# Hybrid attention, retention and memory block with a 32-expert MoE layer

A Trainium2 kernel in Tile, and a series of changes to it. Each change is traced through the code, then its result is given.

The kernel runs one block over 256 tokens: dilated attention and retention, then attention over a memory, then a top-4 mixture of 32 experts taken as 16 pairs. Weights stream from HBM through the 8 KiB slots of `p8`, with `live` and `reserve` bounding how far `pump` reads ahead, while working tiles rotate through the 4 KiB slots of `p4`. Each expert pair gathers its tokens by one-hot matmuls, runs gate, up and down projections in PSUM tiles of `mm`, and `scatter` adds the result into `y` during the next pair's gate projection, or at the end for the last pair. TensorE does matmuls and transposes, ScalarE and VectorE empty PSUM, and waits are derived from the tiles each instruction reads and writes. Most of the code stands inside `tc.manual_schedule()`, and a loop in `extra` afterwards handles experts with more than `CAP` tokens.

## The inputs

The reference program's inputs, by name, type and shape:

~~~text
x: float32 [1, 256, 1024]
mem: float32 [1, 256, 1024]
w_in: float32 [1, 1024, 3584]
ret_norm_g: float32 [1, 8, 64]
w_out: float32 [1, 1024, 1024]
ln1_g: float32 [1, 1024]
ln1_b: float32 [1, 1024]
mem_wq: float32 [1, 1024, 1024]
mem_wk: float32 [1, 1024, 1024]
mem_wv: float32 [1, 1024, 1024]
mem_wo: float32 [1, 1024, 1024]
ln2_g: float32 [1, 1024]
ln2_b: float32 [1, 1024]
router_w: float32 [1, 1024, 32]
router_b: float32 [1, 32]
w_gate: float32 [1, 32, 1024, 1024]
b_gate: float32 [1, 32, 1024]
w_up: float32 [1, 32, 1024, 1024]
b_up: float32 [1, 32, 1024]
w_down: float32 [1, 32, 1024, 1024]
b_down: float32 [1, 32, 1024]
ln3_g: float32 [1, 1024]
ln3_b: float32 [1, 1024]
~~~

## The kernel

This version passes the check below. Parts that the changes do not touch are left out, as marked.

~~~python
from contextlib import ExitStack
import numpy as np
import concourse.bass as bass
import concourse.tile as tile
from concourse import mybir
from concourse.masks import make_identity
F32 = mybir.dt.float32
F32R = mybir.dt.float32r
BF16 = mybir.dt.bfloat16
I32 = mybir.dt.int32
U32 = mybir.dt.uint32
AF = mybir.ActivationFunctionType
ALU = mybir.AluOpType
AX = mybir.AxisListType
PSUM = bass.MemoryType.PSUM
P = 128
S = 256
D = 1024
NE = 32
NPAIR = NE // 2
CAP = 64
KC = D // P
N8 = 22
N4 = 6
AHEAD = 3
NLOOP = 4
SHIFT = 10000
WARM0 = 9
EPS = 1e-5
ALPHA = 2.0 ** 0.25
LIMIT = 7.0
SWI = 1.702
QA, KA, VA, QR, KR, VR, GR = range(7)
def host_consts():
    def rope(theta, half):
        inv = (1.0 / (np.float32(theta) ** (np.arange(half, dtype=np.float32) / np.float32(half)))).astype(np.float32)
        ang = np.arange(S, dtype=np.float32)[:, None] * inv[None, :]
        c, s = np.cos(ang).astype(np.float32), np.sin(ang).astype(np.float32)
        return np.concatenate([c, -s, s], axis=1)
# ... lines 40 to 56 left out
def bcast_row(ap, n):
    return bass.AP(tensor=ap.tensor, offset=ap.offset, ap=[[0, P], [1, n]])
def hybrid_block(tc, I, out, dbg=None):
    with ExitStack() as ctx:
        _body(tc, tc.nc, ctx, I, out, dbg or {})
def _body(tc, nc, ctx, I, out, dbg):
    const = ctx.enter_context(tc.tile_pool(name="const", bufs=1))
    p8 = ctx.enter_context(tc.tile_pool(name="p8", bufs=N8))
    p4 = ctx.enter_context(tc.tile_pool(name="p4", bufs=N4))
    sm = ctx.enter_context(tc.tile_pool(name="sm", bufs=2))
    mm = ctx.enter_context(tc.tile_pool(name="mm", bufs=3, space=PSUM))
    tr = ctx.enter_context(tc.tile_pool(name="tr", bufs=2, space=PSUM))
    manual = ExitStack()
    manual.enter_context(tc.manual_schedule())
    live = [0]
    reserve = [0]
    def tile8(shape, dt=F32, weight=False):
        live[0] += 1
        assert live[0] <= N8, live
        if not weight and reserve[0]:
            reserve[0] -= 1
        return p8.tile([P] + shape, dt, name="t8", tag="t8")
    def free8(n=1, keep=0):
        live[0] -= n
        reserve[0] += keep
    def tile4(shape, dt=F32):
        return p4.tile([P] + shape, dt, name="t4", tag="t4")
    def mm_tile():
        return mm.tile([P, 1024], F32, name="mm", tag="mm")
    def tr_tile():
        return tr.tile([P, 512], F32, name="tr", tag="tr")
    def tr4():
        return tr_tile().rearrange("p (c s) -> p c s", c=4)
    def dump(name, ap):
        if name in dbg:
            nc.gpsimd.dma_start(out=dbg[name], in_=ap)
    def split(h, l, src):
        nc.scalar.copy(out=h, in_=src)
        nc.vector.tensor_sub(out=l, in0=src, in1=h.bitcast(F32))
    tok = [slice(0, P), slice(P, S)]
    half = [slice(0, 512), slice(512, 1024)]
    chunks = []
    def block_view(w, c0):
        return w.rearrange("(k p) d -> p k d", p=P)[:, :, c0:c0 + 512]
    def add_block(w, c0, halves=(0, 1)):
        for i in halves:
            chunks.append(block_view(w, c0)[:, 4 * i:4 * i + 4, :])
    w_in = I["w_in"][0]
    blocks = []
    for j in (QA, KA, QR, KR, VA, VR, GR):
        add_block(w_in, 512 * j)
# ... lines 108 to 119 left out
    NPRE = len(chunks)
    def rows(n, e, kk):
        return I[n][0, e].rearrange("(k p) d -> p k d", p=P)[:, 2 * kk:2 * kk + 2, :]
    for pr in range(NPAIR):
        for n in ("w_gate", "w_up", "w_down"):
            for kk in range(4):
                for e in range(2):
                    chunks.append(rows(n, 2 * pr + e, kk))
    del chunks[-16:]
    def add_cols(n, c0, cn, *parts):
        for ks in parts:
            vs = [I[n][0, NE - 2 + e].rearrange("(k p) d -> p k d", p=P)[:, ks[0]:ks[-1], c0:c0 + cn] for e in range(2)]
            chunks.extend([(vs, [(a - ks[0], b - ks[0]) for a, b in zip(ks, ks[1:])]), None])
    for c in range(2):
        add_cols("w_up", 512 * c, 512, (0, 4), (4, 8))
# ... lines 135 to 138 left out
    def load_next():
        src = chunks[len(wt)]
        if isinstance(src, tuple):
            ts = [tile8(list(v.shape[1:]), weight=True) for v in src[0]]
            wt.extend(ts)
            for k0, k1 in src[1]:
                for t, v in zip(ts, src[0]):
                    nc.sync.dma_start(out=t[:, k0:k1, :], in_=v[:, k0:k1, :])
            return
        t = tile8(list(src.shape[1:]), weight=True)
        wt.append(t)
        nc.sync.dma_start(out=t, in_=src)
    def pump(upto=None):
        while len(wt) < len(chunks) and live[0] + reserve[0] + isinstance(chunks[len(wt)], tuple) < N8 and (upto is None or len(wt) < upto):
            load_next()
    nsplit = [0]
    ready = {}
    def do_split(weight=True):
        n = nsplit[0]
        nsplit[0] += 1
# ... lines 159 to 161 left out
        while len(wt) <= c:
            load_next()
        w = tile8([2, 2, 512], F32R, weight=weight)
        split(w[:, 0], w[:, 1], wt[c][:, 2 * j:2 * j + 2, :])
        if j == 1:
            free8()
# ... lines 168 to 170 left out
    def step(keep=False):
        n = used[0]
        used[0] += 1
        if not keep:
            free8(kept[0])
            kept[0] = 0
        kept[0] += 1
        while nsplit[0] <= n + AHEAD:
            do_split(not keep)
        pump()
        return ready.pop(n)
    at = {}
    def when(n, *fs):
        at.setdefault(n, []).extend(fs)
    def run_at(n):
        for f in at.pop(n, ()):
            f()
    def mm3(ps, lh, ll, rh, rl, start, stop):
        nc.tensor.matmul(ps, lh, rh, start=start, stop=False)
        nc.tensor.matmul(ps, lh, rl, start=False, stop=False)
        nc.tensor.matmul(ps, ll, rh, start=False, stop=stop)
    def nat_step(ps, a, w, k0, ts=(0, 1)):
        for t in ts:
            for k in range(2):
                kk = k0 + k
                mm3(ps[:, t, :], a[0][:, kk, tok[t]], a[1][:, kk, tok[t]], w[0][:, k, :], w[1][:, k, :],
                    kk == 0, kk == KC - 1)
    def t_step(ps, a, w, k0):
        for k in range(2):
            kk = k0 + k
            for c in range(4):
                cs = slice(c * P, (c + 1) * P)
                mm3(ps[:, c, :], w[0][:, k, cs], w[1][:, k, cs], a[0][:, kk, :], a[1][:, kk, :],
                    kk == 0 and c % 2 == 0, kk == KC - 1 and c % 2 == 1)
    def block(kind, a):
        ps = mm_tile()
        ps = ps.rearrange("p (t d) -> p t d", t=2) if kind is nat_step else ps.rearrange("p (c s) -> p c s", c=4)
        for i in range(4):
            kind(ps, a, step(), 2 * i)
            run_at(used[0] - 1)
        return ps
    x_raw = tile8([KC, S])
    xs = (tile8([KC, S], F32R), tile8([KC, S], F32R))
    decay = tile8([8, S])
    att = tile4([1008])
    js = [slice(2 * j, 2 * j + 2) for j in range(4)]
    w_first = [tile8([4, 512], weight=True) for _ in range(2)]
    wt.extend(w_first)
    def load_x(k):
        nc.sync.dma_start(out=x_raw[:, k, :], in_=I["xT"][:, k, :])
    def load_w(c, k):
        nc.sync.dma_start(out=w_first[c][:, k, :], in_=chunks[c][:, k, :])
    def split_x(k, h=nc.scalar.copy):
        h(out=xs[0][:, k, :], in_=x_raw[:, k, :])
        nc.vector.tensor_sub(out=xs[1][:, k, :], in0=x_raw[:, k, :], in1=xs[0][:, k, :].bitcast(F32))
    for k in (slice(0, 1), slice(1, 2), js[1]):
        load_x(k)
        load_w(0, k)
# ... lines 229 to 231 left out
    ones = const.tile([P, P], BF16, name="ones")
    nc.vector.memset(ones, 1.0)
    def warm(n):
        pt = tr4()
        for i in range(n):
            nc.tensor.matmul(pt, ones, ones[:, None, :].to_broadcast([P, 4, P]), start=(i == 0), stop=(i == n - 1))
    warm(WARM0)
    load_next()
    nc.sync.dma_start(out=att[:, 0:496], in_=I["c_att"])
    nc.sync.dma_start(out=att[:, 496:1008], in_=bcast_row(I["ret_norm_g"], 512))
    reserve[0] = 7
    pump()
    nc.sync.dma_start(out=decay, in_=I["c_decay"])
    rot = att[:, 0:240].rearrange("p (t d) -> p t d", t=2)
    mask = att[:, 240:496]
    retg = att[:, 496:1008]
    ident = const.tile([P, P], F32, name="ident")
    make_identity(nc, ident)
    half_neg = const.tile([P, 8], F32, name="half_neg")
# ... lines 251 to 264 left out
    def rsqrt_eps(o, var, n):
        nc.vector.tensor_scalar_add(out=o, in0=var, scalar1=EPS)
        nc.gpsimd.tensor_tensor(out=o, in0=o, in1=half_neg[:, :n], op=ALU.pow)
    T = {}
    def rotate(ps, dst, t, c0, hf, add):
        n = 2 * hf
        c = rot[:, t, c0:c0 + hf]
# ... lines 272 to 285 left out
    def rotated(name, dil):
        ps = T.pop("ps")
        T[name] = tile4([2, 512])
        for t in range(2):
            if dil:
                nc.scalar.copy(out=T[name][:, t, :], in_=ps[:, t, :])
                rotate(ps[:, t, :], T[name][:, t, :], t, 0, 8, nc.vector)
            else:
                rotate(ps[:, t, :], T[name][:, t, :], t, 24, 32, nc.gpsimd)
    def to_t(name, o, i):
        if o not in T:
            T[o] = tile8([2, 4, S])
        for t in range(2):
            pt = tr4()
            for c in range(4):
                nc.tensor.transpose(pt[:, c, :], T[name][:, t, c * P:(c + 1) * P], ident)
            nc.scalar.copy(out=T[o][:, i, :, tok[t]], in_=pt)
    def dil_scores(t, g):
# ... lines 304 to 311 left out
        st = sm.tile([P, 12], F32, name="st", tag="st", bufs=3)
# ... lines 313 to 317 left out
    def dil_exp(t, g):
        s, st = T["s", t, g]
        for i in range(4):
            nc.scalar.activation(out=s[:, i, :], in_=s[:, i, :], func=AF.Exp, bias=st[:, i:i + 1],
                                 accum_out=st[:, 4 + i:5 + i])
    def dil_norm(t, g):
        s, st = T["s", t, g]
        nc.vector.reciprocal(out=st[:, 8:12], in_=st[:, 4:8])
        nc.vector.tensor_tensor(out=s, in0=s, in1=st[:, 8:12].unsqueeze(2).to_broadcast([P, 4, P * (t + 1)]),
                                op=ALU.mult)
    def dil_t(t, g):
        if ("pT", g) not in T:
            T["pT", g] = tile8([4, 384])
        s, st = T["s", t, g]
        for kt in range(t + 1):
            pt = tr4()
            for i in range(4):
                nc.tensor.transpose(pt[:, i, :], s[:, i, kt * P:(kt + 1) * P], ident)
            c0 = (t if kt == 0 else 2) * P
            nc.scalar.copy(out=T["pT", g][:, :, c0:c0 + P], in_=pt)
    def ret_scores(g):
        sT = T["sT", g] = tile8([4, 384])
        qk = T["qk_r"]
        p0 = mm_tile().rearrange("p (h k) -> p h k", h=4)
        p1 = tr4()
        r = slice(g * 64, g * 64 + 64)
        for i in range(4):
            nc.tensor.matmul(p0[:, i, :], qk[r, 1, i, 0:P], qk[r, 0, i, :], start=(i % 2 == 0), stop=(i % 2 == 1))
        for i in range(4):
            nc.tensor.matmul(p1[:, i, :], qk[r, 1, i, P:S], qk[r, 0, i, P:S], start=(i == 0), stop=(i == 3))
        nc.vector.tensor_tensor(out=sT[:, :, 0:S], in0=p0, in1=decay[:, g::2, :], op=ALU.mult)
        nc.vector.tensor_tensor(out=sT[:, :, S:384], in0=p1, in1=decay[:, g::2, 0:P], op=ALU.mult)
    def values(i):
        if i == 0:
            T["v"] = tile8([2, 2, 512])
        nc.scalar.copy(out=T["v"][:, i], in_=T.pop("ps"))
# ... lines 354 to 369 left out
    def ret_out(t):
# ... lines 371 to 382 left out
        st = sm.tile([P, 24], F32, name="rst", tag="rst")
# ... lines 384 to 388 left out
    def ret_var(t):
        r1, st = T["r", t]
        r2 = tile4([8, 64])
        nc.scalar.activation(out=r2, in_=r1, func=AF.Square)
        nc.vector.tensor_reduce(out=st[:, 8:16], in_=r2, axis=AX.X, op=ALU.add)
        nc.vector.tensor_scalar_mul(out=st[:, 8:16], in0=st[:, 8:16], scalar1=1.0 / 64)
        rsqrt_eps(st[:, 16:24], st[:, 8:16], 8)
    def ret_scale(t):
        r1, st = T["r", t]
        nc.vector.tensor_tensor(out=r1, in0=r1, in1=st[:, 16:24].unsqueeze(2).to_broadcast([P, 8, 64]),
                                op=ALU.mult)
        r1f = r1.rearrange("p h d -> p (h d)")
        nc.gpsimd.tensor_tensor(out=r1f, in0=r1f, in1=retg, op=ALU.mult)
    def gates():
        gps = T.pop("ps")
        gr = T["gr"] = tile4([2, 512])
        nc.scalar.activation(out=gr, in_=gps, func=AF.Sigmoid)
        nc.vector.tensor_tensor(out=gr, in0=gr, in1=gps, op=ALU.mult)
    def ret_gate(t):
        r1f = T["r", t][0].rearrange("p h d -> p (h d)")
        nc.vector.tensor_tensor(out=r1f, in0=r1f, in1=T["gr"][:, t, :], op=ALU.mult)
    def ret_t(t):
        r1f = T["r", t][0].rearrange("p h d -> p (h d)")
        mix = T["mix"]
        pt = tr4()
        for c in range(4):
            nc.tensor.transpose(pt[:, c, :], r1f[:, c * P:(c + 1) * P], ident)
        split(mix[0][:, 4:8, tok[t]], mix[1][:, 4:8, tok[t]], pt)
# ... lines 417 to 447 left out
    def ln_params(i):
        g, b = tile4([D]), tile4([D])
        for t, n in ((g, "g"), (b, "b")):
            nc.sync.dma_start(out=t, in_=bcast_row(I[f"ln{i}_{n}"], D))
        return g, b
    ms = (tile8([KC, S], F32R), tile8([KC, S], F32R))
    reserve[0] += 1
    def split_m(j):
        nc.scalar.copy(out=ms[0][:, js[j], :], in_=m_raw[:, js[j], :])
        nc.gpsimd.tensor_sub(out=ms[1][:, js[j], :], in0=m_raw[:, js[j], :], in1=ms[0][:, js[j], :].bitcast(F32))
    class Norm:
        def __init__(self, o, g, b):
            self.o, self.g, self.b = o, g, b
            self.bs = sm.tile([P, 2, 4, 6], F32, name="bs", tag="bs")
            self.mv = sm.tile([P, 2, 4], F32, name="mv", tag="mv")
        def take(self, t, c, ps):
            y = self.o[t][:, half[c]]
            nc.vector.scalar_tensor_tensor(out=y, in0=y, scalar=ALPHA, in1=ps,
                                           op0=ALU.mult, op1=ALU.add)
            nc.vector.bn_stats(out=self.bs[:, t, c, :], in_=y)
        def stats(self, t, cs):
            for q in range(cs.start // 256, cs.stop // 256):
                nc.vector.bn_stats(out=self.bs[:, t, q, :], in_=self.o[t][:, 256 * q:256 * q + 256])
        def rstd(self, t, n=2):
            mv = self.mv[:, t, :]
            nc.vector.bn_aggr(out=mv[:, 0:2], in_=self.bs[:, t, 0:n])
            rsqrt_eps(mv[:, 2:3], mv[:, 1:2], 1)
        def plain(self, t):
            mv = self.mv[:, t, :]
            nc.vector.tensor_scalar(out=mv[:, 3:4], in0=mv[:, 0:1], scalar1=mv[:, 2:3], scalar2=-1.0,
                                    op0=ALU.mult, op1=ALU.mult)
            for c in range(2):
                y = self.o[t][:, half[c]]
                nc.scalar.activation(out=y, in_=y, func=AF.Identity, scale=mv[:, 2:3], bias=mv[:, 3:4])
        def center(self, t):
            for c in range(2):
                y = self.o[t][:, half[c]]
                nc.vector.scalar_tensor_tensor(out=y, in0=y, scalar=self.mv[:, t, 0:1], in1=self.g[:, half[c]],
                                               op0=ALU.subtract, op1=ALU.mult)
        def scale(self, t, each=None):
            for c in range(2):
                y = self.o[t][:, half[c]]
                nc.vector.scalar_tensor_tensor(out=y, in0=y, scalar=self.mv[:, t, 2:3], in1=self.b[:, half[c]],
                                               op0=ALU.mult, op1=ALU.add)
                if each:
                    each(t, c)
        def finish(self, t, each=None):
            self.rstd(t, 4)
            self.center(t)
            self.scale(t, each)
    def pair_blocks(a, before_last):
        pss = [mm_tile().rearrange("p (t d) -> p t d", t=2) for _ in range(2)]
        for c in range(2):
            for i in range(2):
                nat_step(pss[c], a, step(), 2 * i)
                run_at(used[0] - 1)
        before_last()
        return pss
# ... lines 506 to 524 left out
    def x1_t(t):
        for j in range(2):
            pt = tr4()
            for c in range(4):
                nc.tensor.transpose(pt[:, c, :], xn[t][:, (4 * j + c) * P:(4 * j + c + 1) * P], ident)
            split(x1s[0][:, 4 * j:4 * j + 4, tok[t]], x1s[1][:, 4 * j:4 * j + 4, tok[t]], pt)
# ... lines 531 to 533 left out
    def ln1(t):
        n1.center(t)
        n1.scale(t)
# ... lines 537 to 540 left out
    def keep_t(o, c):
        nc.scalar.copy(out=o[:, 4 * c:4 * c + 4, :], in_=T.pop("ps"))
    def mem_scores(g):
        ps = mm_tile().rearrange("p (t h m) -> p t h m", t=2, h=2)
        st = sm.tile([P, 12], F32, name="mst", tag="mst")
# ... lines 546 to 555 left out
    def mem_exp(g):
        ps, st = T["ms", g]
        s = tile4([4, S])
        psv = ps.rearrange("p t h m -> p (t h) m")
        for i in range(4):
            nc.scalar.activation(out=s[:, i, :], in_=psv[:, i, :], func=AF.Exp, bias=st[:, i:i + 1],
                                 scale=0.0625, accum_out=st[:, 4 + i:5 + i])
        T["ms", g] = s, st
    def mem_norm(g):
        s, st = T["ms", g]
        nc.vector.reciprocal(out=st[:, 8:12], in_=st[:, 4:8])
        nc.vector.tensor_tensor(out=s, in0=s, in1=st[:, 8:12].unsqueeze(2).to_broadcast([P, 4, S]), op=ALU.mult)
    def mem_t(g):
        s = T["ms", g][0]
        pmT = T["pm", g] = tile4([2, 2, S])
        for t in range(2):
            pt = tr4()
            for h in range(2):
                for j in range(2):
                    nc.tensor.transpose(pt[:, 2 * h + j, :], s[:, 2 * t + h, j * P:(j + 1) * P], ident)
            nc.scalar.copy(out=pmT[:, :, :, tok[t]], in_=pt.rearrange("p (h j) s -> p h j s", h=2))
    def mem_out(g):
        if g == 0:
            T["c"] = (tile8([KC, S], F32R), tile8([KC, S], F32R))
        cs_, pmT = T["c"], T["pm", g]
        ps = mm_tile().rearrange("p (c s) -> p c s", c=4)
        for c in range(4):
            for j in range(2):
                nc.tensor.matmul(ps[:, c, :], vm[:, j, (4 * g + c) * P:(4 * g + c + 1) * P], pmT[:, c // 2, j, :],
                                 start=(c % 2 == 0 and j == 0), stop=(c % 2 == 1 and j == 1))
        split(cs_[0][:, 4 * g:4 * g + 4, :], cs_[1][:, 4 * g:4 * g + 4, :], ps)
    P2 = []
    when(51, lambda: P2.extend(ln_params(2)))
    when(49, lambda: mem_scores(0))
    when(50, lambda: mem_exp(0))
# ... lines 591 to 600 left out
    free8(2)
    vm = tile8([2, D])
    reserve[0] = 2
    for c in range(2):
        ps = block(nat_step, ms)
        nc.scalar.copy(out=vm[:, :, half[c]], in_=ps)
    free8(2)
    reserve[0] = 0
    rw = sm.tile([P, 2 * P], F32, name="oh", tag="oh", bufs=1).rearrange("p (k e) -> p k e", k=KC)
    nc.sync.dma_start(out=rw, in_=I["router_w"][0].rearrange("(k p) e -> p k e", p=P))
    rb = const.tile([P, NE], F32, name="rb")
    nc.sync.dma_start(out=rb, in_=bcast_row(I["router_b"], NE))
    gb = const.tile([P, 2, KC], F32, name="gb")
    nc.sync.dma_start(out=gb, in_=I["ln2_cols"])
    upper_f = tile4([P])
    nc.sync.dma_start(out=upper_f, in_=I["c_upper"])
    upper = const.tile([P, P], BF16, name="upper")
    nc.gpsimd.tensor_copy(out=upper, in_=upper_f)
    ones_f = const.tile([P, P], F32, name="ones_f")
    nc.gpsimd.memset(ones_f, 1.0)
    iota = const.tile([P, CAP], F32, name="iota")
    nc.gpsimd.iota(iota, pattern=[[1, CAP]], base=-SHIFT, channel_multiplier=0, allow_small_or_imprecise_dtypes=True)
    sel_id = const.tile([P, NE], F32, name="sel_id")
    for j in range(4):
        nc.gpsimd.tensor_copy(out=sel_id[32 * j:32 * j + 32, :], in_=ident[32 * j:32 * j + 32, 32 * j:32 * j + 32])
    rs = sm.tile([P, S + 1], F32, name="ohT", tag="ohT", bufs=1)[:, 0:2 * NE].rearrange("p (j e) -> p j e", j=2)
    cb = const.tile([P, NE], F32, name="cb")
    def router_sums():
        t = tile4([KC, NE])
        for j, o in ((1, t), (0, rw)):
            nc.gpsimd.tensor_tensor(out=o, in0=rw, in1=gb[:, j, :].unsqueeze(2).to_broadcast([P, KC, NE]), op=ALU.mult)
            nc.vector.tensor_reduce(out=rs[:, j, :], in_=o.rearrange("p k e -> p e k"), axis=AX.X, op=ALU.add)
    def router_const():
        pr = tr_tile()[:, 0:2 * NE]
        nc.tensor.matmul(pr, ones_f, rs.rearrange("p j e -> p (j e)"), start=True, stop=True)
        nc.vector.tensor_tensor(out=cb, in0=pr[:, NE:2 * NE], in1=rb, op=ALU.add)
        nc.vector.scalar_tensor_tensor(out=rw, in0=pr[:, None, 0:NE].to_broadcast([P, KC, NE]), scalar=-1.0 / D,
                                       in1=rw, op0=ALU.mult, op1=ALU.add)
    braw = tile4([D])
    for j, n in enumerate(("b_gate", "b_up")):
        nc.sync.dma_start(out=braw[64 * j:64 * j + 32, :], in_=I[n][0])
    when(60, router_sums)
    when(62, router_const)
    when(61, lambda: mem_out(1), lambda: free8())
    pss = pair_blocks(T["c"], lambda: None)
    cs_ = T["c"]
    bias = tile4([D], F32R)
    g2, b2 = P2
    n2 = Norm(xn, g2, b2)
    lg = const.tile([P, 2, NE], F32, name="lg")
    v8 = const.tile([P, 2, 8], F32, name="v8")
    i8 = const.tile([P, 2, 8], U32, name="i8")
    f4 = const.tile([P, 2, 4], F32, name="f4")
    e4 = const.tile([P, 2, 4], F32, name="e4")
    se = const.tile([P, 4], F32, name="se")
    eqs = []
    G = const.tile([P, 2, NE], F32, name="G")
    selb = const.tile([P, 2, NE], BF16, name="selb")
    posm = const.tile([P, 2, NE], F32, name="posm")
    cnt = const.tile([P, NE], F32, name="cnt")
    def z_t(t, c):
        if c == 0:
            T["zt", t] = tile4([KC, P])
        pt = tr4()
        for i in range(4):
            nc.tensor.transpose(pt[:, i, :], xn[t][:, (4 * c + i) * P:(4 * c + i + 1) * P], ident)
        nc.scalar.copy(out=T["zt", t][:, 4 * c:4 * c + 4, :], in_=pt)
    def logits(t, c):
        if c == 0:
            T["pl", t] = mm_tile()[:, 0:NE]
        for k in range(4 * c, 4 * c + 4):
            nc.tensor.matmul(T["pl", t], T["zt", t][:, k, :], rw[:, k, :], start=(k == 0), stop=(k == KC - 1))
    def top(t):
        if t == 0:
            eqs.append(tile4([2, 4, NE]))
        eq = eqs[0]
        nc.vector.scalar_tensor_tensor(out=lg[:, t, :], in0=T["pl", t], scalar=n2.mv[:, t, 2:3], in1=cb,
                                       op0=ALU.mult, op1=ALU.add)
        nc.vector.max(out=v8[:, t, :], in_=lg[:, t, :])
        nc.vector.max_index(out=i8[:, t, :], in_max=v8[:, t, :], in_values=lg[:, t, :])
        nc.vector.tensor_scalar_add(out=f4[:, t, :], in0=i8[:, t, 0:4], scalar1=-float(SHIFT))
        nc.vector.tensor_tensor(out=eq[:, t], in0=iota[:, None, 0:NE].to_broadcast([P, 4, NE]),
                                in1=f4[:, t, :].unsqueeze(2).to_broadcast([P, 4, NE]), op=ALU.is_equal)
        with nc.allow_low_precision("0 or 1"):
            nc.vector.tensor_reduce(out=selb[:, t, :], in_=eq[:, t].rearrange("p j e -> p e j"), axis=AX.X, op=ALU.add)
    def bias_parts():
        for r in (0, 64):
            nc.scalar.copy(out=bias[r:r + 32, :], in_=braw[r:r + 32, :])
            nc.vector.tensor_sub(out=bias[r + 32:r + 64, :], in0=braw[r:r + 32, :], in1=bias[r:r + 32, :].bitcast(F32))
    ws = [[step(keep=c + i > 0) for i in range(2)] for c in range(2)]
    for c in range(2):
# ... lines 692 to 717 left out
    warm(7)
    pp = tr_tile()[:, 0:96].rearrange("p (a e) -> p a e", e=NE)
    nc.tensor.matmul(pp[:, 0, :], upper, selb[:, 0, :], start=True, stop=False)
    nc.tensor.matmul(pp[:, 1, :], ones, selb[:, 0, :], start=False, stop=False)
    nc.tensor.matmul(pp[:, 2, :], ones, selb[:, 0, :], start=False, stop=False)
    nc.tensor.matmul(pp[:, 1, :], upper, selb[:, 1, :], start=False, stop=False)
    nc.tensor.matmul(pp[:, 2, :], ones, selb[:, 1, :], start=False, stop=True)
    nc.vector.scalar_tensor_tensor(out=posm, in0=selb, scalar=-float(SHIFT), in1=pp[:, 0:2, :],
                                   op0=ALU.mult, op1=ALU.add)
    nc.scalar.copy(out=cnt, in_=pp[:, 2, :])
    warm(4)
    def weights():
        eq = eqs[0]
        nc.vector.tensor_tensor(out=e4, in0=v8[:, :, 0:4], in1=v8[:, :, 0:1].to_broadcast([P, 2, 4]), op=ALU.subtract)
        nc.scalar.activation(out=e4, in_=e4, func=AF.Exp)
        nc.vector.tensor_reduce(out=se[:, 0:2], in_=e4, axis=AX.X, op=ALU.add)
        nc.vector.reciprocal(out=se[:, 2:4], in_=se[:, 0:2])
        nc.vector.tensor_tensor(out=e4, in0=e4, in1=se[:, 2:4].unsqueeze(2).to_broadcast([P, 2, 4]), op=ALU.mult)
        eqf = eq.rearrange("p t j e -> p (t j) e")
        nc.vector.tensor_tensor(out=eqf, in0=eqf, in1=e4.rearrange("p t j -> p (t j)").unsqueeze(2)
                                .to_broadcast([P, 8, NE]), op=ALU.mult)
        nc.vector.tensor_reduce(out=G, in_=eq.rearrange("p t j e -> p t e j"), axis=AX.X, op=ALU.add)
    def spread(a):
        return a.unsqueeze(3).to_broadcast([P, 2, 2, CAP])
    def masks(pos):
        oh = sm.tile([P, 2 * P], F32, name="oh", tag="oh", bufs=1).rearrange("p (t s) -> p t s", t=2)
        nc.vector.tensor_tensor(out=oh.rearrange("p t (e s) -> p t e s", e=2), in0=spread(pos),
                                in1=iota[:, None, None, :].to_broadcast([P, 2, 2, CAP]), op=ALU.is_equal)
        return oh
    def pick(selc):
        selt = sm.tile([P, 2, CAP], F32R, name="selt", tag="selt", bufs=1)
        nc.vector.tensor_copy(out=selt, in_=selc.unsqueeze(2).to_broadcast([P, 2, CAP]))
        return selt
    def gather(oh, xg=None):
        xg = tile4([KC, P]) if xg is None else xg
        for j in range(2):
            px = tr4()
            for c in range(4):
                ds_ = slice((4 * j + c) * P, (4 * j + c + 1) * P)
                for t in range(2):
                    nc.tensor.matmul(px[:, c, :], xn[t][:, ds_], oh[:, t, :], start=(c == 0 and t == 0),
                                     stop=(c == 3 and t == 1))
            for c in range(4):
                k = 4 * j + c
                nc.scalar.activation(out=xg[:, k, :], in_=px[:, c, :], func=AF.Identity, scale=gb[:, 0, k:k + 1],
                                     bias=gb[:, 1, k:k + 1])
        return xg
    def back(oh, gw):
        po = tr_tile()[:, 0:S]
        pw = tr_tile()[:, 0:2]
        for t in range(2):
            nc.tensor.transpose(po[:, tok[t]], oh[:, t, :], ident)
        for t in range(2):
            nc.tensor.matmul(pw, oh[:, t, :], gw[:, t, :], start=(t == 0), stop=(t == 1))
        ohT = sm.tile([P, S + 1], F32, name="ohT", tag="ohT", bufs=1)
        nc.scalar.copy(out=ohT[:, 0:S], in_=po)
        for e in range(2):
            r = slice(CAP * e, CAP * e + CAP)
            nc.scalar.copy(out=ohT[r, S:S + 1], in_=pw[r, e:e + 1])
        return ohT
    def scaled(o, ps, ohT):
        nc.scalar.activation(out=o, in_=ps, func=AF.Identity, scale=ohT[:, S:S + 1])
    def pair_mm(ps, lhs, w, kk, c, first, last):
        for k in range(2):
            for e in range(2):
                r = slice(64 * e, 64 * e + 64)
                nc.tensor.matmul(ps[r, half[c]], lhs[:, 2 * kk + k, r], w(e, k),
                                 start=(first and k == 0), stop=(last and k == 1))
    def biased(selt, j):
        ps = mm_tile()
        r = slice(64 * j, 64 * j + 64)
        sl = selt[r].rearrange("p e s -> p (e s)")
        for c in range(2):
            nc.tensor.matmul(ps[:, half[c]], sl, bias[r, half[c]], start=True, stop=False)
        return ps
    def ff(xg, selt, j, get, mid=None):
        ps = biased(selt, j)
        for kk in range(4):
            w = get()
            for c in range(2):
                pair_mm(ps, xg, lambda e, k: w[e][:, k, half[c]], kk, c, False, kk == 3)
            free8(2)
            if kk == 0 and mid:
                mid()
        return ps
    def gate(ps, g=None):
        g = tile4([D]) if g is None else g
        nc.vector.tensor_scalar_min(out=ps, in0=ps, scalar1=LIMIT)
        nc.scalar.activation(out=g, in_=ps, func=AF.Sigmoid, scale=SWI)
        nc.vector.tensor_tensor(out=g, in0=ps, in1=g, op=ALU.mult)
        return g
    def swiglu(ps, g, cs=(0, 1)):
        for c in cs:
            p = ps[:, half[c]]
            nc.vector.tensor_scalar(out=p, in0=p, scalar1=LIMIT, scalar2=-LIMIT, op0=ALU.min, op1=ALU.max)
            nc.vector.scalar_tensor_tensor(out=g[:, half[c]], in0=p, scalar=1.0, in1=g[:, half[c]],
                                           op0=ALU.add, op1=ALU.mult)
        return g
    def h_t(u, hT=None, cs=(0, 1)):
        hT = tile4([KC, P]) if hT is None else hT
        for j in cs:
            ph = tr4()
            for c in range(4):
                nc.tensor.transpose(ph[:, c, :], u[:, (4 * j + c) * P:(4 * j + c + 1) * P], ident)
            nc.scalar.copy(out=hT[:, 4 * j:4 * j + 4, :], in_=ph)
        return hT
    def down(hT, get, ohT, o=None, mid=None):
        ps = mm_tile()
        for kk in range(4):
            w = get()
            for c in range(2):
                pair_mm(ps, hT, lambda e, k: w[e][:, k, half[c]], kk, c, kk == 0, kk == 3)
            free8(2)
            if kk == 1 and mid:
                mid()
        o = tile4([D]) if o is None else o
        scaled(o, ps, ohT)
        return o
    def scatter(o, ohT, cs=half, after=None):
        for c in cs:
            for t in range(2):
                py = tr_tile()[:, 0:c.stop - c.start]
                nc.tensor.matmul(py, ohT[:, tok[t]], o[:, c], start=True, stop=True)
                nc.vector.tensor_tensor(out=y[t][:, c], in0=y[t][:, c], in1=py, op=ALU.add)
                if after:
                    after(t, c)
    wpos = [NPRE]
    def stream_get():
        pump()
        n = wpos[0]
        wpos[0] += 2
        while len(wt) < n + 2:
            load_next()
        return wt[n], wt[n + 1]
    def static_masks(pr):
        return masks(posm[:, :, 2 * pr:2 * pr + 2])
    def static_pick(pr):
        return pick(sel_id[:, 2 * pr:2 * pr + 2])
    def static_back(oh, pr):
        return back(oh, G[:, :, 2 * pr:2 * pr + 2])
    y = []
    def init_y():
        y.extend((tile4([D]), g2))
        for t in range(2):
            nc.vector.scalar_tensor_tensor(out=y[t], in0=xn[t], scalar=ALPHA, in1=g2, op0=ALU.mult, op1=ALU.mult)
        for t in range(2):
            nc.vector.scalar_tensor_tensor(out=y[t], in0=b2, scalar=ALPHA, in1=y[t], op0=ALU.mult, op1=ALU.add)
    def load_bias():
        bd = T["bd"] = tile4([D])
        for c in range(2):
            nc.scalar.dma_start(out=bd[32 * c:32 * c + NE, 0:512], in_=I["b_down"][0][:, half[c]])
    def add_bias():
        bd = T["bd"]
        for t in range(2):
            pg = tr_tile()
            nc.tensor.transpose(pg[0:NE, 0:P], G[:, t, :], ident)
            for c in range(2):
                nc.scalar.copy(out=bd[32 * c:32 * c + NE, 512 + P * t:512 + P * t + P], in_=pg[0:NE, 0:P])
        for t in range(2):
            for c in range(2):
                pb = tr_tile()
                r = slice(32 * c, 32 * c + NE)
                nc.tensor.matmul(pb, bd[r, 512 + P * t:512 + P * t + P], bd[r, 0:512], start=True, stop=True)
                nc.vector.tensor_tensor(out=y[t][:, half[c]], in0=y[t][:, half[c]], in1=pb, op=ALU.add)
    ni = const.tile([P, 4], F32, name="ni")
    ni32 = const.tile([P, 1], I32, name="ni32")
    back_by = const.tile([P, 3 * NPAIR], F32, name="back_by")
    def tables():
        nc.vector.tensor_reduce(out=ni[:, 0:1], in_=cnt, axis=AX.X, op=ALU.max)
        for r in range(1, 4):
            nc.vector.tensor_scalar(out=ni[:, r:r + 1], in0=ni[:, 0:1], scalar1=float(CAP * r) + 0.5,
                                    scalar2=float(NPAIR), op0=ALU.is_gt, op1=ALU.mult)
        nc.vector.tensor_reduce(out=ni[:, 0:1], in_=ni[:, 1:4], axis=AX.X, op=ALU.add)
        nc.vector.tensor_copy(out=ni32, in_=ni[:, 0:1])
        for r in range(3):
            nc.gpsimd.memset(back_by[:, NPAIR * r:NPAIR * r + NPAIR], -float(CAP * (r + 1)))
    def extra():
        with tc.For_i(0, n_extra, 1) as i:
            pr = i % NPAIR
            pst = const.tile([P, 2, 2], F32, name="pst")
            gst = const.tile([P, 2, 2], F32, name="gst")
            sst = const.tile([P, 2], F32, name="sst")
            by = const.tile([P, 1], F32, name="by")
# ... lines 901 to 903 left out
            nc.vector.tensor_copy(out=sst, in_=sel_id[:, bass.ds(pr * 2, 2)])
            ta, tb = [tile8([D], weight=True) for _ in range(2)]
            ws = [tile8([2, D], weight=True) for _ in range(NLOOP)]
            as_t = lambda a: a.rearrange("p (k s) -> p k s", k=KC)
            oh = masks(pst)
            selt = pick(sst)
            xg = gather(oh, as_t(ta))
            ohT = back(oh, gst)
            count = [0]
            def getter(n):
                def get():
                    kk, j = count[0] % 4, 2 * (count[0] % (NLOOP // 2))
                    count[0] += 1
                    for e in range(2):
                        src = I[n][0, bass.ds(pr * 2 + e, 1)].rearrange("o k d -> (o k) d")
                        nc.sync.dma_start(out=ws[j + e], in_=src.rearrange("(k p) d -> p k d", p=P)
                                          [:, 2 * kk:2 * kk + 2, :])
                    return ws[j:j + 2]
                return get
            g = gate(ff(xg, selt, 0, getter("w_gate")), tb)
            u = swiglu(ff(xg, selt, 1, getter("w_up")), g)
            scatter(down(h_t(u, as_t(ta)), getter("w_down"), ohT, tb), ohT, after=n3.stats)
    LN3 = {}
    def load_rows():
        gb3 = LN3["gb"] = tile8([2, D])
        for j, n in enumerate("gb"):
            nc.sync.dma_start(out=gb3[0:1, j, :], in_=I[f"ln3_{n}"])
    def spread_rows():
        gb3 = LN3["gb"]
        for j in range(2):
            for c in range(2):
                pt = tr_tile()
                nc.tensor.matmul(pt, ones_f[0:1, :], gb3[0:1, j, half[c]], start=True, stop=True)
                nc.scalar.copy(out=gb3[:, j, half[c]], in_=pt)
    prev = None
    oh = static_masks(0)
    selt = static_pick(0)
    xg = gather(oh)
    for pr in range(NPAIR - 1):
        if pr == 1:
            load_bias()
        if pr == NPAIR - 5:
            reserve[0] = 1
        if pr == NPAIR - 4:
            load_rows()
        ps = ff(xg, selt, 0, stream_get, (lambda: scatter(*prev)) if pr else None)
        if pr == 0:
            weights()
            init_y()
        g = gate(ps)
        ohT = static_back(oh, pr)
        oh = static_masks(pr + 1)
        u = swiglu(ff(xg, selt, 1, stream_get, add_bias if pr == 1 else None), g)
        xg, selt = gather(oh), static_pick(pr + 1)
        prev = (down(h_t(u), stream_get, ohT, mid=spread_rows if pr == NPAIR - 3 else None), ohT)
        if pr == 0:
            tables()
    n_extra = nc.values_load(ni32[0:1, 0:1], min_val=0, max_val=3 * NPAIR)
    g = gate(ff(xg, selt, 0, stream_get, lambda: scatter(*prev)))
    def cols_mm(ps, lhs, w, k0, j0):
        for k in range(4):
            for e in range(2):
                r = slice(64 * e, 64 * e + 64)
                nc.tensor.matmul(ps[r, :], lhs[:, k0 + k, r], w[e][:, j0 + k, :],
                                 start=(k0 + k == 0 and lhs is not xg), stop=(k0 + k == KC - 1))
    ohT = static_back(oh, NPAIR - 1)
    ps = biased(selt, 1)
    hT = tile4([KC, P])
    for c in range(2):
        for i in range(2):
            cols_mm(ps[:, half[c]], xg, stream_get(), 4 * i, 0)
            free8(2)
            if (c, i) == (1, 0):
                h_t(g, hT, (0,))
        swiglu(ps, g, (c,))
    h_t(g, hT, (1,))
    n3 = Norm(y, LN3["gb"][:, 0, :], LN3["gb"][:, 1, :])
    o = tile4([D])
    o_v = out.rearrange("(t p) d -> p t d", p=P)
    for c0, n in ((0, 512), (512, 256), (768, 256)):
        cs = slice(c0, c0 + n)
        ps = mm_tile()[:, 0:n]
        for k0 in range(0, KC, 4):
            if k0 == 0 or n == 512:
                w = stream_get()
                free8(2)
            cols_mm(ps, hT, w, k0, k0 % (2048 // n))
        scaled(o[:, cs], ps, ohT)
        scatter(o, ohT, (cs,), n3.stats)
    manual.close()
    extra()
    for t in range(2):
        n3.finish(t, each=lambda t, c: (nc.sync, nc.scalar)[c].dma_start(out=o_v[:, t, half[c]],
                                                                         in_=y[t][:, half[c]]))
_INS = ["x", "xT", "memT", "w_in", "ret_norm_g", "w_out", "ln1_g", "ln1_b", "mem_wq", "mem_wk", "mem_wv", "mem_wo",
        "ln2_g", "ln2_b", "router_w", "router_b", "w_gate", "b_gate", "w_up", "b_up", "w_down", "b_down",
        "ln3_g", "ln3_b"]
def host_layout(inputs):
    a = {n: np.ascontiguousarray(np.asarray(inputs[n])) for n in inputs if n not in ("x", "mem")}
    x = np.asarray(inputs["x"])[0]
    mem = np.asarray(inputs["mem"])[0]
    a["x"] = np.ascontiguousarray(x)
    a["xT"] = np.ascontiguousarray(x.T.reshape(KC, P, S).transpose(1, 0, 2))
    a["memT"] = np.ascontiguousarray(mem.T.reshape(KC, P, S).transpose(1, 0, 2))
    a["ln2_cols"] = np.ascontiguousarray(
        np.stack([np.asarray(inputs[n]).reshape(KC, P).T for n in ("ln2_g", "ln2_b")], axis=1))
    a.update(host_consts())
    return a
def kernel(**inputs):
# ... lines 1013 to 1017 left out
    for n in sorted(a):
        arrays[f"in_{n}_dram"] = a[n]
        aps[n] = nc.dram_tensor(f"in_{n}_dram", a[n].shape, mybir.dt.from_np(a[n].dtype), kind="ExternalInput").ap()
    o = nc.dram_tensor("out_0_dram", (1, S, D), F32, kind="ExternalOutput").ap()
# ... lines 1022 to 1026 left out
~~~

## The check

Each version is built for the chip and then run in the instruction-level simulator with its race detector on. The run must end, and the outputs must be finite and agree with the reference within bounds. A version can fail by a data race (a PSUM bank conflict among them), a semaphore race, a deadlock, NaN or inf, wrong values, a read of memory that it has not written, or a refusal by the build. The simulator fills memory that was never written with NaN and refuses most reads of bytes that still belong to an earlier tile. Tile gives a tile its slot at its first write; tiles of one tag take their slots in the order in which the code first writes them, while other ready work may be reordered; a deadlock over slots is found when the kernel is built.

## Change 1, to the kernel above

~~~diff
--- before.py
+++ after.py
@@ -859,15 +859,13 @@
     def init_y():
         y.extend((tile4([D]), g2))
         for t in range(2):
-            nc.vector.scalar_tensor_tensor(out=y[t], in0=xn[t], scalar=ALPHA, in1=g2, op0=ALU.mult, op1=ALU.mult)
+            nc.vector.tensor_tensor(out=y[t], in0=xn[t], in1=g2, op=ALU.mult)
         for t in range(2):
-            nc.vector.scalar_tensor_tensor(out=y[t], in0=b2, scalar=ALPHA, in1=y[t], op0=ALU.mult, op1=ALU.add)
-    def load_bias():
-        bd = T["bd"] = tile4([D])
+            nc.vector.tensor_tensor(out=y[t], in0=y[t], in1=b2, op=ALU.add)
+    def add_bias():
+        bd = tile4([D])
         for c in range(2):
             nc.scalar.dma_start(out=bd[32 * c:32 * c + NE, 0:512], in_=I["b_down"][0][:, half[c]])
-    def add_bias():
-        bd = T["bd"]
         for t in range(2):
             pg = tr_tile()
             nc.tensor.transpose(pg[0:NE, 0:P], G[:, t, :], ident)
@@ -878,7 +876,8 @@
                 pb = tr_tile()
                 r = slice(32 * c, 32 * c + NE)
                 nc.tensor.matmul(pb, bd[r, 512 + P * t:512 + P * t + P], bd[r, 0:512], start=True, stop=True)
-                nc.vector.tensor_tensor(out=y[t][:, half[c]], in0=y[t][:, half[c]], in1=pb, op=ALU.add)
+                nc.vector.scalar_tensor_tensor(out=y[t][:, half[c]], in0=y[t][:, half[c]], scalar=ALPHA, in1=pb,
+                                               op0=ALU.mult, op1=ALU.add)
     ni = const.tile([P, 4], F32, name="ni")
     ni32 = const.tile([P, 1], I32, name="ni32")
     back_by = const.tile([P, 3 * NPAIR], F32, name="back_by")
@@ -940,8 +939,6 @@
     selt = static_pick(0)
     xg = gather(oh)
     for pr in range(NPAIR - 1):
-        if pr == 1:
-            load_bias()
         if pr == NPAIR - 5:
             reserve[0] = 1
         if pr == NPAIR - 4:
@@ -953,9 +950,9 @@
         g = gate(ps)
         ohT = static_back(oh, pr)
         oh = static_masks(pr + 1)
-        u = swiglu(ff(xg, selt, 1, stream_get, add_bias if pr == 1 else None), g)
+        u = swiglu(ff(xg, selt, 1, stream_get), g)
         xg, selt = gather(oh), static_pick(pr + 1)
-        prev = (down(h_t(u), stream_get, ohT, mid=spread_rows if pr == NPAIR - 3 else None), ohT)
+        prev = (down(h_t(u), stream_get, ohT, mid={0: add_bias, NPAIR - 3: spread_rows}.get(pr)), ohT)
         if pr == 0:
             tables()
     n_extra = nc.values_load(ni32[0:1, 0:1], min_val=0, max_val=3 * NPAIR)
~~~

The change takes `ALPHA` out of `init_y`, applies it in `add_bias` instead, folds `load_bias` into `add_bias`, and runs that in the first pair's `down` rather than the second pair's up projection. Two things are to be checked: whether each half of `y[0]` and `y[1]` is scaled by `ALPHA` exactly once before any `scatter` adds to it, and whether `bd` can get a `p4` slot inside that `down`.

`add_bias` loops over `t` and `c`, so its four `scalar_tensor_tensor` calls touch each 512-column half of `y[0]` and `y[1]` once, multiplying by `ALPHA` before adding `pb`. `init_y` leaves `xn[t]` times `g2` plus `b2`, so the sum is the old one. `y[1]` is `g2` itself, yet the product for `t` of 0 reads `g2` before `t` of 1 overwrites it. The entry `0: add_bias` fires at `kk == 1` of the first `down`, after `weights()` has written `G`. The first `scatter` belongs to `pr` of 1, because `pr` of 0 passes `None`. Each half is scaled exactly once, in time.

When `bd` is first written, `bias`, `y[0]`, `g2`, the next `xg` and `hT` are needed: five slots. `b2` ended in `init_y`, `eq` in `weights`, the old `xg` with the up projection, and `u` with the eight transposes of `h_t`. None of these waits on `bd`, which is the sixth of six. `o` is written after the last `down` matmuls, when `hT` and `bd` are finished.

Verdict: it passes the check.

Result: the version passed the check.

## Change 2, on top of change 1

~~~diff
--- before.py
+++ after.py
@@ -90,9 +90,9 @@
     def dump(name, ap):
         if name in dbg:
             nc.gpsimd.dma_start(out=dbg[name], in_=ap)
-    def split(h, l, src):
-        nc.scalar.copy(out=h, in_=src)
-        nc.vector.tensor_sub(out=l, in0=src, in1=h.bitcast(F32))
+    def split(hi, lo, src, h=nc.scalar.copy, l=nc.vector.tensor_sub):
+        h(out=hi, in_=src)
+        l(out=lo, in0=src, in1=hi.bitcast(F32))
     tok = [slice(0, P), slice(P, S)]
     half = [slice(0, 512), slice(512, 1024)]
     chunks = []
@@ -189,6 +189,19 @@
         nc.tensor.matmul(ps, lh, rh, start=start, stop=False)
         nc.tensor.matmul(ps, lh, rl, start=False, stop=False)
         nc.tensor.matmul(ps, ll, rh, start=False, stop=stop)
+    class Parts:
+        def __init__(self, *gs):
+            self.t = {}
+            for g in gs:
+                self.new(g)
+        def new(self, g):
+            self.t[g] = tile8([2, 4, S], F32R)
+        def __call__(self, part, k, cols=slice(0, S)):
+            return self.t[k // 4][:, part, k % 4, cols]
+        def split(self, ks, src, cols=slice(0, S), **kw):
+            g, k0 = divmod(ks.start, 4)
+            k = slice(k0, k0 + ks.stop - ks.start)
+            split(self.t[g][:, 0, k, cols], self.t[g][:, 1, k, cols], src, **kw)
     def nat_step(ps, a, w, k0, ts=(0, 1)):
         for t in ts:
             for k in range(2):
@@ -623,7 +636,7 @@
     sel_id = const.tile([P, NE], F32, name="sel_id")
     for j in range(4):
         nc.gpsimd.tensor_copy(out=sel_id[32 * j:32 * j + 32, :], in_=ident[32 * j:32 * j + 32, 32 * j:32 * j + 32])
-    rs = sm.tile([P, S + 1], F32, name="ohT", tag="ohT", bufs=1)[:, 0:2 * NE].rearrange("p (j e) -> p j e", j=2)
+    rs = const.tile([P, 2, NE], F32, name="rs")
     cb = const.tile([P, NE], F32, name="cb")
     def router_sums():
         t = tile4([KC, NE])
@@ -637,8 +650,8 @@
         nc.vector.scalar_tensor_tensor(out=rw, in0=pr[:, None, 0:NE].to_broadcast([P, KC, NE]), scalar=-1.0 / D,
                                        in1=rw, op0=ALU.mult, op1=ALU.add)
     braw = tile4([D])
-    for j, n in enumerate(("b_gate", "b_up")):
-        nc.sync.dma_start(out=braw[64 * j:64 * j + 32, :], in_=I[n][0])
+    for j, n in enumerate(("b_gate", "b_down", "b_up")):
+        nc.sync.dma_start(out=braw[32 * j:32 * j + 32, :], in_=I[n][0])
     when(60, router_sums)
     when(62, router_const)
     when(61, lambda: mem_out(1), lambda: free8())
@@ -653,7 +666,7 @@
     f4 = const.tile([P, 2, 4], F32, name="f4")
     e4 = const.tile([P, 2, 4], F32, name="e4")
     se = const.tile([P, 4], F32, name="se")
-    eqs = []
+    eq = tile4([2, 4, NE])
     G = const.tile([P, 2, NE], F32, name="G")
     selb = const.tile([P, 2, NE], BF16, name="selb")
     posm = const.tile([P, 2, NE], F32, name="posm")
@@ -671,9 +684,6 @@
         for k in range(4 * c, 4 * c + 4):
             nc.tensor.matmul(T["pl", t], T["zt", t][:, k, :], rw[:, k, :], start=(k == 0), stop=(k == KC - 1))
     def top(t):
-        if t == 0:
-            eqs.append(tile4([2, 4, NE]))
-        eq = eqs[0]
         nc.vector.scalar_tensor_tensor(out=lg[:, t, :], in0=T["pl", t], scalar=n2.mv[:, t, 2:3], in1=cb,
                                        op0=ALU.mult, op1=ALU.add)
         nc.vector.max(out=v8[:, t, :], in_=lg[:, t, :])
@@ -727,7 +737,6 @@
     nc.scalar.copy(out=cnt, in_=pp[:, 2, :])
     warm(4)
     def weights():
-        eq = eqs[0]
         nc.vector.tensor_tensor(out=e4, in0=v8[:, :, 0:4], in1=v8[:, :, 0:1].to_broadcast([P, 2, 4]), op=ALU.subtract)
         nc.scalar.activation(out=e4, in_=e4, func=AF.Exp)
         nc.vector.tensor_reduce(out=se[:, 0:2], in_=e4, axis=AX.X, op=ALU.add)
@@ -857,25 +866,20 @@
         return back(oh, G[:, :, 2 * pr:2 * pr + 2])
     y = []
     def init_y():
-        y.extend((tile4([D]), g2))
+        y.extend(tile4([D]) for t in range(2))
         for t in range(2):
             nc.vector.tensor_tensor(out=y[t], in0=xn[t], in1=g2, op=ALU.mult)
-        for t in range(2):
             nc.vector.tensor_tensor(out=y[t], in0=y[t], in1=b2, op=ALU.add)
     def add_bias():
-        bd = tile4([D])
-        for c in range(2):
-            nc.scalar.dma_start(out=bd[32 * c:32 * c + NE, 0:512], in_=I["b_down"][0][:, half[c]])
+        gt = tile4([S])
         for t in range(2):
             pg = tr_tile()
             nc.tensor.transpose(pg[0:NE, 0:P], G[:, t, :], ident)
-            for c in range(2):
-                nc.scalar.copy(out=bd[32 * c:32 * c + NE, 512 + P * t:512 + P * t + P], in_=pg[0:NE, 0:P])
+            nc.scalar.copy(out=gt[32:64, tok[t]], in_=pg[0:NE, 0:P])
         for t in range(2):
             for c in range(2):
                 pb = tr_tile()
-                r = slice(32 * c, 32 * c + NE)
-                nc.tensor.matmul(pb, bd[r, 512 + P * t:512 + P * t + P], bd[r, 0:512], start=True, stop=True)
+                nc.tensor.matmul(pb, gt[32:64, tok[t]], braw[32:64, half[c]], start=True, stop=True)
                 nc.vector.scalar_tensor_tensor(out=y[t][:, half[c]], in0=y[t][:, half[c]], scalar=ALPHA, in1=pb,
                                                op0=ALU.mult, op1=ALU.add)
     ni = const.tile([P, 4], F32, name="ni")
@@ -924,23 +928,23 @@
             scatter(down(h_t(u, as_t(ta)), getter("w_down"), ohT, tb), ohT, after=n3.stats)
     LN3 = {}
     def load_rows():
-        gb3 = LN3["gb"] = tile8([2, D])
+        LN3["rows"] = tile4([D])
         for j, n in enumerate("gb"):
-            nc.sync.dma_start(out=gb3[0:1, j, :], in_=I[f"ln3_{n}"])
+            nc.sync.dma_start(out=LN3["rows"][32 * j:32 * j + 1, :], in_=I[f"ln3_{n}"])
+        reserve[0] = 1
     def spread_rows():
-        gb3 = LN3["gb"]
+        LN3["gb"] = tile8([2, D])
         for j in range(2):
             for c in range(2):
                 pt = tr_tile()
-                nc.tensor.matmul(pt, ones_f[0:1, :], gb3[0:1, j, half[c]], start=True, stop=True)
-                nc.scalar.copy(out=gb3[:, j, half[c]], in_=pt)
+                r = slice(32 * j, 32 * j + 1)
+                nc.tensor.matmul(pt, ones_f[r, :], LN3["rows"][r, half[c]], start=True, stop=True)
+                nc.scalar.copy(out=LN3["gb"][:, j, half[c]], in_=pt)
     prev = None
     oh = static_masks(0)
     selt = static_pick(0)
     xg = gather(oh)
     for pr in range(NPAIR - 1):
-        if pr == NPAIR - 5:
-            reserve[0] = 1
         if pr == NPAIR - 4:
             load_rows()
         ps = ff(xg, selt, 0, stream_get, (lambda: scatter(*prev)) if pr else None)
~~~

The change adds `Parts`, moves `b_down` into `braw`, gives `y[1]` its own tile, puts `rs` in `const`, and stages the `ln3` rows in a `p4` tile. Two things are to be checked: whether six `p4` slots cover every tile live at once from `init_y` through `spread_rows`, and whether `braw[32:64]` still holds `b_down` when the matmuls of `add_bias` read it.

`braw` now carries `b_down` and is read by the matmuls of `add_bias`, so it keeps its `p4` slot into the first `down`. `bias` serves every `ff`, and `y[0]` and `y[1]` are two lasting tiles. Before `mid` runs, `gather` has written the next `xg` and `h_t` has written `hT`, while `g2`, `b2`, `eq`, the old `xg` and `u` are finished; in `init_y`, `y[1]` is a seventh tile, but the up projection needs nothing from `y` and frees the old `xg` for it. `braw`, `bias`, `y[0]`, `y[1]`, `xg` and `hT` fill six of six slots.

The copy into `gt[32:64, tok[t]]` is the first write of `gt` and needs a seventh. The `pb` matmuls read `gt`, so they wait and `braw` stays held. The `kk` 2 and 3 matmuls, last readers of `hT`, follow them on TensorE, whose instructions `tc.manual_schedule()` keeps in the order written. `xg` is for the second pair. Nothing frees a slot, weight loads stall behind, and the build deadlocks.

`braw[32:64]` itself is intact: `j` of 1 loads it and `bias_parts` only reads `braw`. Keeping it is what takes the sixth slot.

Verdict: it deadlocks.

Result: the version deadlocked.

~~~text
DeadlockException: Deadlock detected!
Tile t4_2334 (needed by I-2337, InstTensorCopy from kernel.py::878) is waiting for a slot of tag 't4' (without tag= or offset=, a tile's tag is its name) of pool 'p4' (bufs=6); all of that tag's slots are held by t4_1826, t4_1922, t4_2190, t4_2191, t4_2267, t4_2296.
Tile t8_2365 (needed by I-2366, InstDMACopy from kernel.py::150) is waiting for a slot of tag 't8' (without tag= or offset=, a tile's tag is its name) of pool 'p8' (bufs=22); all of that tag's slots are held by t8_2032, t8_2147, t8_2149, t8_2159, t8_2161, t8_2171, t8_2173, t8_2215, t8_2217, t8_2227, t8_2229, t8_2239, t8_2241, t8_2251, t8_2253, t8_2310, t8_2312, t8_2322, t8_2324, t8_2353, t8_2355, t8_915.
If the tiles on a line above must be live at the same time, raise bufs= for their tag or give some of them another tag.
[cut]
~~~

## Change 3, to the kernel above

This one passes the check and is taken as given; a later change starts from it.

~~~diff
--- before.py
+++ after.py
@@ -90,9 +90,9 @@
     def dump(name, ap):
         if name in dbg:
             nc.gpsimd.dma_start(out=dbg[name], in_=ap)
-    def split(h, l, src):
-        nc.scalar.copy(out=h, in_=src)
-        nc.vector.tensor_sub(out=l, in0=src, in1=h.bitcast(F32))
+    def split(hi, lo, src, h=nc.scalar.copy, l=nc.vector.tensor_sub):
+        h(out=hi, in_=src)
+        l(out=lo, in0=src, in1=hi.bitcast(F32))
     tok = [slice(0, P), slice(P, S)]
     half = [slice(0, 512), slice(512, 1024)]
     chunks = []
@@ -189,6 +189,19 @@
         nc.tensor.matmul(ps, lh, rh, start=start, stop=False)
         nc.tensor.matmul(ps, lh, rl, start=False, stop=False)
         nc.tensor.matmul(ps, ll, rh, start=False, stop=stop)
+    class Parts:
+        def __init__(self, *gs):
+            self.t = {}
+            for g in gs:
+                self.new(g)
+        def new(self, g):
+            self.t[g] = tile8([2, 4, S], F32R)
+        def __call__(self, part, k, cols=slice(0, S)):
+            return self.t[k // 4][:, part, k % 4, cols]
+        def split(self, ks, src, cols=slice(0, S), **kw):
+            g, k0 = divmod(ks.start, 4)
+            k = slice(k0, k0 + ks.stop - ks.start)
+            split(self.t[g][:, 0, k, cols], self.t[g][:, 1, k, cols], src, **kw)
     def nat_step(ps, a, w, k0, ts=(0, 1)):
         for t in ts:
             for k in range(2):
~~~

## Change 4, on top of change 1

~~~diff
--- before.py
+++ after.py
@@ -863,14 +863,13 @@
         for t in range(2):
             nc.vector.tensor_tensor(out=y[t], in0=y[t], in1=b2, op=ALU.add)
     def add_bias():
+        gt = tile4([S])
         bd = tile4([D])
-        for c in range(2):
-            nc.scalar.dma_start(out=bd[32 * c:32 * c + NE, 0:512], in_=I["b_down"][0][:, half[c]])
+        nc.scalar.dma_start(out=bd[0:NE, :], in_=I["b_down"][0])
         for t in range(2):
             pg = tr_tile()
             nc.tensor.transpose(pg[0:NE, 0:P], G[:, t, :], ident)
-            for c in range(2):
-                nc.scalar.copy(out=bd[32 * c:32 * c + NE, 512 + P * t:512 + P * t + P], in_=pg[0:NE, 0:P])
+            nc.scalar.copy(out=gt[0:NE, tok[t]], in_=pg[0:NE, 0:P])
         for t in range(2):
             for c in range(2):
                 pb = tr_tile()
~~~

The change loads `b_down` into `bd[0:NE, :]` with one DMA and copies the transposed `G` into a separate tile `gt`. Two things are to be checked: whether the matmuls into `pb` take their operands from the rows and columns where `G` and `b_down` now lie, and whether `p4` has slots for both `gt` and `bd` during the first pair's `down`.

The matmuls still read `bd[r, 512 + P * t:512 + P * t + P]` and `bd[r, 0:512]`, though `G` now goes to `gt`. For `c` of 0 the left operand is therefore `b_down`, and for `c` of 1 partitions 32 to 63 are unwritten. These faults would show only when the kernel runs; slots are settled earlier, in the build.

When `add_bias` starts, `bias`, `y[0]`, `g2` as `y[1]`, the next `xg` and `hT` hold five of six `p4` slots. The DMA is the first write of `bd` and takes the sixth. The copy into `gt` needs a seventh and waits. The two `pg` tiles therefore stay in the two `tr` slots, and the first `pb` matmul cannot get a `tr` slot.

That matmul is a reader of `bd`, so `bd` stays. Behind it on TensorE, whose instructions `tc.manual_schedule()` keeps in the order written, stand the `kk` 2 and 3 matmuls that finish with `hT`. `bias`, `y` and `xg` serve later pairs. `gt` never gets its slot: a deadlock.

Verdict: it deadlocks.

Result: the version deadlocked.

~~~text
DeadlockException: Deadlock detected!
Tile t4_2332 (needed by I-2337, InstTensorCopy from kernel.py::872) is waiting for a slot of tag 't4' (without tag= or offset=, a tile's tag is its name) of pool 'p4' (bufs=6); all of that tag's slots are held by t4_1603, t4_1921, t4_2189, t4_2265, t4_2294, t4_2333.
Tile tr_2341 (needed by I-2342, InstMatmult from kernel.py::877) is waiting for a slot of tag 'tr' (without tag= or offset=, a tile's tag is its name) of pool 'tr' (bufs=2); all of that tag's slots are held by tr_2335, tr_2338.
[cut]
~~~

## Change 5, on top of change 3

~~~diff
--- before.py
+++ after.py
@@ -872,15 +872,13 @@
     def init_y():
         y.extend((tile4([D]), g2))
         for t in range(2):
-            nc.vector.scalar_tensor_tensor(out=y[t], in0=xn[t], scalar=ALPHA, in1=g2, op0=ALU.mult, op1=ALU.mult)
+            nc.vector.tensor_tensor(out=y[t], in0=xn[t], in1=g2, op=ALU.mult)
         for t in range(2):
-            nc.vector.scalar_tensor_tensor(out=y[t], in0=b2, scalar=ALPHA, in1=y[t], op0=ALU.mult, op1=ALU.add)
-    def load_bias():
-        bd = T["bd"] = tile4([D])
+            nc.vector.tensor_tensor(out=y[t], in0=y[t], in1=b2, op=ALU.add)
+    def add_bias():
+        bd = tile4([D])
         for c in range(2):
             nc.scalar.dma_start(out=bd[32 * c:32 * c + NE, 0:512], in_=I["b_down"][0][:, half[c]])
-    def add_bias():
-        bd = T["bd"]
         for t in range(2):
             pg = tr_tile()
             nc.tensor.transpose(pg[0:NE, 0:P], G[:, t, :], ident)
@@ -891,7 +889,8 @@
                 pb = tr_tile()
                 r = slice(32 * c, 32 * c + NE)
                 nc.tensor.matmul(pb, bd[r, 512 + P * t:512 + P * t + P], bd[r, 0:512], start=True, stop=True)
-                nc.vector.tensor_tensor(out=y[t][:, half[c]], in0=y[t][:, half[c]], in1=pb, op=ALU.add)
+                nc.vector.scalar_tensor_tensor(out=y[t][:, half[c]], in0=y[t][:, half[c]], scalar=ALPHA, in1=pb,
+                                               op0=ALU.mult, op1=ALU.add)
     ni = const.tile([P, 4], F32, name="ni")
     ni32 = const.tile([P, 1], I32, name="ni32")
     back_by = const.tile([P, 3 * NPAIR], F32, name="back_by")
@@ -953,8 +952,6 @@
     selt = static_pick(0)
     xg = gather(oh)
     for pr in range(NPAIR - 1):
-        if pr == 1:
-            load_bias()
         if pr == NPAIR - 5:
             reserve[0] = 1
         if pr == NPAIR - 4:
@@ -966,9 +963,9 @@
         g = gate(ps)
         ohT = static_back(oh, pr)
         oh = static_masks(pr + 1)
-        u = swiglu(ff(xg, selt, 1, stream_get, add_bias if pr == 1 else None), g)
+        u = swiglu(ff(xg, selt, 1, stream_get), g)
         xg, selt = gather(oh), static_pick(pr + 1)
-        prev = (down(h_t(u), stream_get, ohT, mid=spread_rows if pr == NPAIR - 3 else None), ohT)
+        prev = (down(h_t(u), stream_get, ohT, mid={0: add_bias, NPAIR - 3: spread_rows}.get(pr)), ohT)
         if pr == 0:
             tables()
     n_extra = nc.values_load(ni32[0:1, 0:1], min_val=0, max_val=3 * NPAIR)
~~~

The change moves the `ALPHA` factor from `init_y` into the accumulation in `add_bias`, merges `load_bias` into it, and runs it midway through the first pair's `down`. Two things are to be checked: whether `bd` obtains a `p4` slot without waiting on a tile released only later, and whether `add_bias` reaches every half of `y` once, after `init_y` and before the first `scatter`.

`p4` has six slots. At `kk == 1` of the first `down`, `bias`, `y[0]`, `g2` (which is `y[1]`), the `xg` of the second pair and `hT` are in use. The last read of `eq` is in `weights()`, that of `b2` in `init_y`, that of the first `xg` in the up projection, and that of `u` in the transposes of `h_t`, all coded before the DMA into `bd` and needing nothing from it. `bd` gets the sixth slot. The two `pg` tiles are emptied by ScalarE copies and each `pb` by VectorE, so two `tr` slots rotate. `o` comes after the last `down` matmul, which ends `hT`.

`init_y` runs in `pr` of 0 right after `weights()`, and leaves the product with `g2` plus `b2`. `add_bias` sits in the same pair's `down` and visits `t` 0 and 1 with `c` 0 and 1: four halves, each multiplied by `ALPHA` and then given `pb`. For `pr` of 0 `ff` receives `None`, so `scatter` first runs in the next pair. Every half is scaled once, between the two.

Verdict: it passes the check.

Result: the version passed the check.
